# A change to a kernel

A Trainium2 kernel in Tile. Each change is traced through the code before it is run; then its result is given, and at the end why.

## The inputs

From the reference program:

~~~python
D_MODEL = 1024
BATCH = 1
SEQ = 512
DEPTH = 2
N_EVEN = (DEPTH + 1) // 2
N_ODD = DEPTH // 2
RMS_EPS = 1e-6
L2_EPS = 1e-6
D_FF = ((8 * D_MODEL + 3 * 256 - 1) // (3 * 256)) * 256
A_WIDTH = 256
A_CONV = 3
GDN_HEADS = 6
GDN_HEAD_DIM = 128
GDN_WIDTH = GDN_HEADS * GDN_HEAD_DIM
GDN_CONV = 4
GDN_CHUNK = 64
EV_SPLITS = (A_WIDTH, A_WIDTH, A_WIDTH, 3 * GDN_WIDTH, GDN_WIDTH, GDN_HEADS, GDN_HEADS)
EV_IN_COLS = sum(EV_SPLITS)
EV_MIX_WIDTH = A_WIDTH + GDN_WIDTH
RWKV_HEADS = 8
RWKV_HEAD_DIM = 64
RWKV_WIDTH = RWKV_HEADS * RWKV_HEAD_DIM
RWKV_W_LORA = 64
RWKV_A_LORA = 64
RWKV_V_LORA = 32
RWKV_G_LORA = 128
RWKV_LN_EPS = 64e-5
RWKV_SPLITS = (RWKV_WIDTH, RWKV_WIDTH, RWKV_WIDTH, RWKV_W_LORA, RWKV_A_LORA, RWKV_G_LORA)
RWKV_SHIFT_COLS = sum(RWKV_SPLITS)
MLA_HEADS = 8
MLA_NOPE = 64
MLA_ROPE = 32
MLA_V = 64
MLA_QK_DIM = MLA_NOPE + MLA_ROPE
MLA_Q_LORA = 512
MLA_KV_LORA = 256
MLA_WIDTH = MLA_HEADS * MLA_V
MLA_SPLITS = (MLA_Q_LORA, MLA_KV_LORA, MLA_ROPE)
~~~

The reference program's inputs, by name, type and shape:

~~~text
x: float32 [1, 512, 1024]
positions: int32 [1, 512]
norm_mix: float32 [2, 1024]
norm_ffn: float32 [2, 1024]
ffn_w_gu: float32 [2, 1024, 5632]
ffn_w_down: float32 [2, 2816, 1024]
ev_w_in: float32 [1, 1024, 3852]
ev_conv_a: float32 [1, 3, 256]
ev_conv_qkv: float32 [1, 4, 2304]
ev_a_log: float32 [1, 6]
ev_dt_bias: float32 [1, 6]
ev_out_norm: float32 [1, 128]
ev_w_out: float32 [1, 1024, 1024]
od_w_in: float32 [1, 1024, 2592]
od_shift_mu: float32 [1, 1792]
od_w0: float32 [1, 512]
od_w2: float32 [1, 64, 512]
od_a0: float32 [1, 512]
od_a2: float32 [1, 64, 512]
od_g2: float32 [1, 128, 512]
od_k_k: float32 [1, 512]
od_k_a: float32 [1, 512]
od_r_k: float32 [1, 8, 64]
od_lnx_w: float32 [1, 512]
od_lnx_b: float32 [1, 512]
od_vres_w1: float32 [0, 1024, 32]
od_vres_mu: float32 [0, 32]
od_vres_v0: float32 [0, 512]
od_vres_v2: float32 [0, 32, 512]
od_qa_norm: float32 [1, 512]
od_kva_norm: float32 [1, 256]
od_w_uq: float32 [1, 512, 768]
od_w_ukv: float32 [1, 256, 1024]
od_q_ln: float32 [1, 96]
od_k_ln: float32 [1, 96]
od_w_out: float32 [1, 1024, 1024]
~~~

## The kernel

This version passes the check below. Parts that the changes do not touch are left out, as marked.

~~~python
import bisect
import numpy as np
from contextlib import ExitStack
import concourse.bass as bass
import concourse.tile as tile
from concourse import mybir
F32 = mybir.dt.float32
F32R = mybir.dt.float32r
I32 = mybir.dt.int32
AF = mybir.ActivationFunctionType
OP = mybir.AluOpType
AX = mybir.AxisListType
PSUM = bass.MemoryType.PSUM
T = 512
D = 1024
KD = D // 128
D_FF = 2816
KF = D_FF // 128
EPS = 1e-6
EAGER = True
class Plan:
# ... lines 22 to 71 left out
    def when(self, ap, write=False, pe=False):
        name, p0, p1, f0, f1 = self.span(ap)
        t = self.base.get(name, 0.0)
        for u in self.uses.get(name, ()):
            if u[0] < p1 and p0 < u[1] and u[2] < f1 and f0 < u[3]:
                t = max(t, 0.0 if pe and u[6] else u[4], u[5] if write else 0.0)
        return t
    def note(self, outs, ins, t, pe=False):
# ... lines 80 to 82 left out
        for ap in ins:
            name, p0, p1, f0, f1 = self.span(ap)
            l = self.uses.setdefault(name, [])
            hit = False
            for u in l:
                if p0 <= u[0] and u[1] <= p1 and f0 <= u[2] and u[3] <= f1:
                    u[5] = max(u[5], t)
                    hit = hit or u[:4] == [p0, p1, f0, f1]
            if not hit:
                l.append([p0, p1, f0, f1, 0.0, t, False])
            self.last[name] = max(self.last.get(name, 0.0), t)
        for ap in outs:
            name, p0, p1, f0, f1 = self.span(ap)
            l = self.uses.setdefault(name, [])
            l[:] = [u for u in l if not (p0 <= u[0] and u[1] <= p1 and f0 <= u[2] and u[3] <= f1)]
            l.append([p0, p1, f0, f1, t, 0.0, pe])
# ... lines 99 to 114 left out
    def clear(self, ps, t):
        t = max(t, self.base.get(ps.tensor.name, 0.0), self.when(ps, True, True))
        for r0, r1, _ in sorted(self.turns(ps)[1]):
# ... lines 118 to 120 left out
    def place_op(self, e, cost, late, outs, ins):
        t = max([self.when(a) for a in ins] + [self.when(a, True) for a in outs])
        turns = [self.turns(a) for a in (*ins, *outs) if a.space == PSUM]
        while True:
            t, i = self.gap(e, t, cost)
            free = max([w[1] for d, _ in turns for w in d if w[0] <= t] +
                       [r[1] for _, d in turns for r in d if r[2] != e and r[0] < t + cost + late and r[1] > t], default=0.0)
# ... lines 128 to 142 left out
    def product(self, load, cost, out, ins, transpose=False):
        ready = max([self.when(out, True, True)] + [self.when(a) + 0.02 for a in ins])
        writes, reads = self.turns(out)
        at = max(ready, self.now)
        for r0, r1, _ in sorted(reads):
            if r0 < at + cost + 0.1 and r1 > at:
                at = ready = r1
        _, p0, p1, _, _ = self.span(out)
        cols = set(range(p0 // 32, (p1 + 31) // 32))
        alone = bool(cols & self.cols)
        if alone:
            start = max(self.now + 0.027 * (len(self.cols) > len(cols)), max(ready, self.started) + load)
            self.cols, self.now = cols, start + cost
        else:
            start = max(self.started + 0.01, max(ready, self.started) + load / 2)
# ... lines 158 to 210 left out
class Core:
# ... lines 212 to 214 left out
    def __init__(self, ctx, tc, I, O, first):
        self.ctx, self.tc, self.nc, self.I, self.O, self.first = ctx, tc, tc.nc, I, O, first
# ... lines 217 to 223 left out
        self.ps = self.pool(ctx, "ps", space=PSUM)
        self.pp, self.banks = None, {}
        self.V, self.A, self.G = (Engine(self, e, n) for e, n in ((self.nc.vector, "V"), (self.nc.scalar, "A"), (self.nc.gpsimd, "G")))
# ... lines 227 to 240 left out
    def nm(self, s):
        self.n += 1
        return f"{s}_{self.n}"
# ... lines 244 to 263 left out
    def dma(self, out, src):
        t = self.plan.op("D", max(0.46, int(np.prod(out.shape)) * 4 / 3.5e5), 2.0, [out], [src])
        self.emit(t, lambda: self.nc.sync.dma_start(out, src))
# ... lines 267 to 273 left out
    def const(self, name):
        return self.tile(self.con, list(self.I[name].shape), F32, "c_" + name)
    def big(self, dt=F32):
        return self.tile(self.mov, [128, KD, T], dt, "big", 4, typed=True)
# ... lines 278 to 280 left out
    def weight(self, src, kt, m):
        n = kt * m
        part = lambda dt=F32R: self.tile(self.low, [128, 512], dt, "w", 12, typed=True)
        out = []
        for a in range(0, n, 512):
            w = min(512, n - a)
            if isinstance(src, tuple):
                hi, lo = part(), part()
                for t, x in zip((hi, lo), src):
                    self.dma(t[:, :w].bitcast(F32), x[:, a:a + w])
            else:
                raw, hi, lo = part(F32), part(), part()
                self.dma(raw[:, :w], src[:, a:a + w])
# ... lines 294 to 297 left out
    def splits(self, pool):
# ... lines 299 to 309 left out
        for i, (src, to) in enumerate(self.parts):
# ... lines 311 to 319 left out
    def matmul(self, out, lhsT, rhs, **kw):
        m, n = (int(np.prod(x.shape[1:])) for x in (lhsT, rhs))
        t = self.plan.product(m * (2 if rhs.dtype == F32R else 4) / 2400, n * (1 if rhs.dtype == F32R else 4) / 2400 + 0.003, out, [lhsT, rhs])
        self.emit(t, lambda: self.nc.tensor.matmul(out, lhsT, rhs, **kw))
    def transpose(self, out, x, ident):
        t = self.plan.product(0.107, 0.055, out, [x], True)
        self.emit(t, lambda: self.nc.tensor.transpose(out, x, ident))
# ... lines 327 to 345 left out
    def run(self, *streams):
        p, main = self.plan, self.cur
        main.spawned += 1
        self.live = [Stream(s, 0.0, main.key + (main.spawned, i)) for i, s in enumerate(streams)]
        while self.live:
# ... lines 351 to 372 left out
            w = next(e.gen, self)
# ... lines 374 to 378 left out
        if self.first:
            with self.tc.manual_schedule():
                for _, _, instr in sorted(self.ops, key=lambda o: o[:2]):
# ... lines 382 to 387 left out
    def do(self, stream):
        while True:
            try:
                next(stream)
# ... lines 392 to 397 left out
    def copy(self, out, x, scale=None):
        ins = [x] + [scale] * is_ap(scale)
        kw = {} if scale is None else {"scale": scale}
        if self.soonest("tensor_copy", kw, out, ins, (self.A, self.V)) is self.A:
            self.A.activation(out, x, AF.Copy, **kw)
        elif scale is None:
            self.V.tensor_copy(out, x)
        else:
            self.V.tensor_scalar(out, x, scale, None, op0=OP.mult)
# ... lines 407 to 423 left out
        return self.tile(pool, [128, T], F32, slot, n, self.nm(tag + "ps"))
# ... lines 425 to 434 left out
    def rel(self, tag="mm"):
        self.held[tag] -= 1
    def mm(self, ps, w, xs, first=True, last=True, late=False):
        n = len(xs)
        if late:
            for i, ((hi, lo), (xh, _)) in enumerate(zip(w, xs)):
# ... lines 441 to 443 left out
            for i, ((hi, _), (_, xl)) in enumerate(zip(w, xs)):
# ... lines 445 to 448 left out
        for i, ((hi, lo), (xh, xl)) in enumerate(zip(w, xs)):
# ... lines 450 to 454 left out
    def narrow(self, w, xs):
        ps = yield from self.take()
        n = sum(map(len, xs))
        i = 0
        for k, x in enumerate(xs):
# ... lines 460 to 465 left out
    def project(self, src, xs, kt=KD, m=128, tag="mm", late=False):
        if self.live:
            yield from self.lock()
            w = self.weight(src, kt, m)
            ps = (yield from self.take(tag))[:m]
        else:
            ps = self.bank(tag)[:m]
            w = self.weight(src, kt, m)
        yield from self.mm(ps, w, xs, late=late)
        if self.live:
            self.flying -= 1
        return ps
# ... lines 478 to 482 left out
    def norm_begin(self, gain):
# ... lines 484 to 486 left out
        return [(self.xh[:, k], self.xl[:, k]) for k in range(KD)]
# ... lines 488 to 502 left out
    def norm_col(self, sums):
        self.col = col = self.tile(self.act, [128, 8], F32, "rscol", 2)
        self.V.tensor_scalar(col[:, 4:8], sums, 1.0 / D, EPS, op0=OP.mult, op1=OP.add)
        self.G.tensor_tensor(col[:, 0:4], col[:, 4:8], self.mhalf[:, 0:1].to_broadcast([128, 4]), op=OP.pow)
# ... lines 507 to 509 left out
        ps = (yield from self.take(tag)) if self.live else self.bank(tag)
        self.norm_sum(ps)
        return (yield from self.norm_rows(ps, tag))
    def norm_rows(self, ps, tag):
        yield self.col
        for c in range(4):
            self.matmul(ps[:, c * 128:(c + 1) * 128], self.col[:, c:c + 1].to_broadcast([128, 128]), self.ident, start=True, stop=True)
# ... lines 517 to 519 left out
            self.rel(tag)
        return rs, self.col
    def ffn(self, fp, l, xs, xres, more, done):
        I, V, A = self.I, self.V, self.A
        half, ring = KF // 2, KD + 5
        hid = [[t[:, k] for k in range(KD)] for t in (self.big(F32R), self.big(F32R))]
        for part, t in zip(hid, more):
            part += [t[:, k] for k in range(ring - KD)]
        split = self.splits(fp) if l == 0 else iter(())
        for f0 in (0, half):
            hs = []
            for f in range(f0, f0 + half):
                pg = self.do(self.project(I["w_gu"][l, 2 * f], xs, tag="mf"))
                pu = self.do(self.project(I["w_gu"][l, 2 * f + 1], xs, tag="mf"))
                if f == 0:
                    rs, _ = self.do(self.norm_end("mm"))
                g, u, h = self.x2k(), self.x2k(), self.x2k()
                V.tensor_tensor(g, pg, rs[:], op=OP.mult)
                A.activation(g, g, AF.Silu)
                V.tensor_tensor(u, pu, rs[:], op=OP.mult)
                V.tensor_tensor(h, g, u, op=OP.mult)
                hi, lo = (part[f % ring] for part in hid)
                A.activation(hi, h, AF.Copy)
                V.tensor_tensor(lo, h, hi, op=OP.subtract)
# ... lines 544 to 550 stand in the diff
                    self.do(self.mm(ps, w, hs[a:b], first=a == 0, last=b == half))
                V.tensor_tensor(xres[:, c], ps, xres[:, c], op=OP.add)
                if f0:
                    done(c, xres[:, c])
    def even(self, gain, consts):
        tc, I, ident = self.tc, self.I, self.ident
        H, N, U = 6, 4, 24
        self.SLACK, self.plan.LEVEL = 0.52, 0.5
        self.plan.AHEAD = 0.5
        V, A, G, E, PE = self.V, self.A, self.G, self.E, self
        with ExitStack() as ctx:
            gp = self.pool(ctx, "gdn")
            self.phase(ctx, "gdn", mx=3, sc=4)
            take, rel = self.take, self.rel
            def tl(shape, tag, dt=F32, bufs=1):
                return self.tile(gp, [128] + shape, dt, tag, bufs)
            tmp = self.x2k
            def cst(name):
                src = I[name]
                consts[name] = t = tl(list(src.shape)[1:], name)
                return t
            cw, cwa, onorm = cst("conv_qkv"), cst("conv_a"), cst("out_norm")
            alog, dtb = cst("a_log"), cst("dt_bias")
            incl, negm = cst("incl"), cst("negm")
# ... lines 575 to 586 left out
            blk = lambda n: slice(n * 128, (n + 1) * 128)
            rs = oT = yh = yl = None
            zs, done = {}, set()
            ready = lambda *k: lambda: all(x in done for x in k)
            decays = ready(*(("d", h) for h in range(H)))
            x = self.big()
            xh, xl = self.big(F32R), self.big(F32R)
            xs = [(xh[:, k], xl[:, k]) for k in range(KD)]
            sqs = []
            self.fed = 0
            def feed():
                for k in range(KD):
                    self.dma(x[:, k], I["xT"][k])
# ... lines 600 to 607 left out
                for name, t in consts.items():
                    self.dma(t, I[name])
                G.tensor_scalar(cw, cw, 0.5, None, op0=OP.mult)
                done.add("fed")
            def norm():
                nonlocal rs
                p = yield from take("mx")
                for k in range(KD):
                    yield lambda: len(sqs) > k
                    yield sqs[k]
                    for n in range(N):
                        PE.matmul(p[32 * n:32 * n + 32, 0:128], self.ones[:, 0:32], sqs[k][:, blk(n)], start=k == 0, stop=k == KD - 1)
                yield ready("fed")
                self.copy(sqs[0][:, 0:128], p[:, 0:128])
                yield sqs[0][:, 0:128]
                PE.transpose(p[:, 128:256], sqs[0][:, 0:128], ident)
                self.norm_col(p[:, 128:256:32])
                rs, _ = yield from self.norm_rows(p, "mx")
                done.add("rs")
            def gates():
                wb = tmp()[:, 0:256]
                self.dma(wb, I["w_ba"])
                w3 = wb.rearrange("p (k c) -> p k c", c=32)
                V.tensor_tensor(w3, w3, gain[:, :, None].to_broadcast([128, KD, 32]), op=OP.mult)
                ps = yield from self.narrow(wb, [(x[:, k],) for k in range(KD)])
                done.add("ba")
                yield ready("rs")
# ... lines 635 to 639 left out
                for n in range(N):
                    PE.matmul(pt[:, n * 12:(n + 1) * 12], ba[:, blk(n)], self.stack[:, 0:12], start=True, stop=True)
# ... lines 642 to 644 left out
                V.tensor_tensor(gx, tok[:, 6:12], dtb[:, :, None].to_broadcast([128, H, N]), op=OP.add)
# ... lines 646 to 651 left out
                V.scalar_tensor_tensor(g, sp, -1.0, alog[:, :, None].to_broadcast([128, H, N]), op0=OP.mult, op1=OP.mult)
# ... lines 653 to 665 left out
            def decay(h):
                yield ready("g")
                pb = yield from take("mx")
                for n in range(N):
                    u = h * N + n
                    PE.matmul(pb[:, blk(n)], gf[:, u:u + 1].to_broadcast([128, 128]), incl, start=True, stop=True)
                for n in range(N):
                    u = h * N + n
                    V.scalar_tensor_tensor(dm[:, u], pb[:, blk(n)], gc[:, u:u + 1], negm, op0=OP.subtract, op1=OP.min)
# ... lines 675 to 678 left out
            def conv(j):
# ... lines 680 to 683 left out
                ps = yield from self.project(I["w_ev"][j], xs, tag=tag)
                yield ready("rs")
# ... lines 686 to 692 left out
            def squares(x, out, scale, eps):
# ... lines 694 to 697 left out
                for n in range(N):
                    PE.matmul(p[32 * n:32 * n + 32, 0:128], self.ones[:, 0:32], sq[:, blk(n)], start=True, stop=True)
                self.copy(sq[:, 0:128], p[:, 0:128])
                yield sq[:, 0:128]
                PE.transpose(p[:, 128:256], sq[:, 0:128], ident)
                V.tensor_scalar(out, p[:, 128:256:32], scale, eps, op0=OP.mult, op1=OP.add)
                rel("mx")
            def keys(h):
# ... lines 706 to 711 left out
                yield ready(("d", h))
                yield kT[:, h]
                pk = yield from take("sc")
                for n in range(N):
                    PE.matmul(pk[:, blk(n)], kT[:, h, blk(n)], kT[:, h, blk(n)], start=True, stop=True)
                for n in range(N):
                    u = h * N + n
                    V.tensor_tensor_reduce(tl([128], "junk", bufs=2), pk[:, blk(n)], ident, 1.0, 1e-6, OP.mult, OP.add, ssk[:, u:u + 1])
                G.tensor_tensor(R[:, us], ssk[:, us], self.mhalf[:, 0:1].to_broadcast([128, N]), op=OP.pow)
# ... lines 721 to 724 left out
                for n in range(N):
                    u = h * N + n
                    V.scalar_tensor_tensor(L0[:, u], pk[:, blk(n)], r2b[:, u:u + 1], dm[:, u], op0=OP.mult, op1=OP.mult)
                rel("sc")
                done.add(("k", h))
            def inverses():
                nonlocal oT, yh
                yield ready(*(("k", h) for h in range(H)))
                yield from self.invert(L0)
                yield None
                oT, yh = self.big(), self.big(F32R)
                done.add("inv")
            def queries(h):
# ... lines 738 to 744 left out
                for n in range(N):
                    PE.matmul(pk[:, blk(n)], kT[:, h, blk(n)], q0[:, blk(n)], start=True, stop=True)
                for n in range(N):
                    u = h * N + n
                    V.scalar_tensor_tensor(dm[:, u], pk[:, blk(n)], R[:, u:u + 1], dm[:, u], op0=OP.mult, op1=OP.mult)
# ... lines 750 to 752 left out
            def values(h):
# ... lines 754 to 760 left out
                for n in range(N):
                    PE.transpose(pt[:, blk(n)], v0[:, blk(n)], ident)
                V.tensor_tensor(rv[:, h], pt.rearrange("p (n d) -> p n d", d=128),
                                rinv[:, h * N:(h + 1) * N, None].to_broadcast([128, N, 128]), op=OP.mult)
                rel("mx")
                done.add(("v", h))
            def scan(h):
                yield ready("inv", ("v", h), ("q", h))
                S = None
                for n in range(N):
# ... lines 771 to 774 left out
                    if n > 0:
                        yield S, self.clear(p)
                        PE.matmul(p[:, 0:128], kT[:, h, blk(n)], S, start=True, stop=True)
                        rhs = tl([128], "rhs", bufs=4)
                        V.scalar_tensor_tensor(rhs, p[:, 0:128], neg_eg[:, u:u + 1], rv[:, h, n], op0=OP.mult, op1=OP.add)
                    if n < N - 1:
                        PE.transpose(p[:, 256:384], kT[:, h, blk(n)], ident)
                        kt = tl([128], "kt", bufs=8)
                        self.copy(kt, p[:, 256:384])
# ... lines 784 to 787 left out
                    if n < N - 1:
                        V.tensor_scalar(vk, p[:, 128:256], brk[:, u:u + 1], None, op0=OP.mult)
                        yield vk, self.clear(p)
                        PE.matmul(p[:, 256:384], kt, vk, start=True, stop=True)
# ... lines 792 to 797 left out
                    if n > 0:
                        PE.matmul(p[:, 384:512], qT[:, h, blk(n)], Sp, start=True, stop=False)
# ... lines 800 to 807 left out
                yield ready(("z", h), *(("o", h, n) for n in range(N)))
                E.tensor_tensor(oT[:, h], oT[:, h], zs[h], op=OP.mult)
                split(h)
            def turn(h, n, p, o):
                PE.transpose(p[:, 0:128], o, ident)
                self.copy(oT[:, h, blk(n)], p[:, 0:128], onorm[:, 0:1])
# ... lines 814 to 816 left out
            def split(k):
                self.copy(yh[:, k], oT[:, k])
                done.add(("y", k))
            def low():
                nonlocal yl
                yield ready("inv", *(("px", i) for i in range(H + 2)))
                yl = self.big(F32R)
                for k in (6, 7, 0, 1, 2, 3, 4, 5):
                    yield ready(("y", k))
                    E.tensor_tensor(yl[:, k], oT[:, k], yh[:, k], op=OP.subtract)
            def zgate(h):
                ps = yield from self.project(I["w_ev"][18 + h], xs)
# ... lines 829 to 832 left out
                if h >= 4:
                    yield ready(("y", h - 4))
# ... lines 835 to 837 left out
            def convs(j):
                t = []
                for i in (26, 28, 24):
                    ps = yield from self.project(I["w_ev"][i + j], xs)
# ... lines 842 to 854 left out
                split(H + j)
# ... lines 856 to 860 left out
            streams += [kinds[s[0]](int(s[1])) for s in "z0 z1 v0 q0 v1 q1 z2 z3 v2 q2 v3 q3 v4 q4 v5 q5 c0 c1 z4 z5".split()]
            self.run(*streams)
        return [(yh[:, k], yl[:, k]) for k in range(KD)]
    def invert(self, L):
        V, A, G, E, PE = self.V, self.A, self.G, self.E, self
        U = 24
        b1, b2 = self.big(), self.big()
        d, nt, x, tmp = (b1[:, 2 * i:2 * i + 2].rearrange("p k t -> p (k t)").rearrange("p (a b) -> p a b", b=32) for i in range(4))
# ... lines 869 to 876 left out
        for j in range(31):
            m = 31 - j
            sh = [128, m, j + 1]
            E.tensor_tensor(tmp[:, j + 1:, 0:j + 1], nt[:, j + 1:, j:j + 1].to_broadcast(sh),
                            x[:, j:j + 1, 0:j + 1].to_broadcast(sh), op=OP.mult)
# ... lines 882 to 943 left out
    def rope_tables(self):
        I, V, A = self.I, self.V, self.A
        pi = self.x2k(I32)
        pos = I["pos"]
        self.dma(pi, bass.AP(tensor=pos.tensor, offset=pos.offset, ap=[[0, 128], [1, T]]))
        invf = self.const("invf")
        self.dma(invf, I["invf"])
# ... lines 951 to 956 left out
        for i, ph in enumerate((np.pi / 2, 0.0)):
# ... lines 958 to 969 left out
    def rope_turn(self):
        for t, tk in self.rope:
            p = yield from self.take("mx")
            for n in range(4):
                self.transpose(p[:, n * 16:(n + 1) * 16], t[:16, n * 128:(n + 1) * 128], self.ident[:16, :16])
            self.V.tensor_copy(tk, p[:, :64].rearrange("p (n c) -> p n c", c=16))
            self.rel("mx")
    def invert64(self, L, mem):
        V, A, G, E, PE = self.V, self.A, self.G, self.E, self
        d, nt, x, tmp = (mem[:, 1024 * i:1024 * i + 1024].rearrange("p (a b) -> p a b", b=32) for i in range(4))
# ... lines 980 to 990 left out
        for j in range(31):
            m = 31 - j
            sh = [128, m, j + 1]
            E.tensor_tensor(tmp[:, j + 1:, 0:j + 1], nt[:, j + 1:, j:j + 1].to_broadcast(sh),
                            x[:, j:j + 1, 0:j + 1].to_broadcast(sh), op=OP.mult)
# ... lines 996 to 1036 left out
    def odd(self, xs, old, out):
        tc, I, ident = self.tc, self.I, self.ident
        V, A, G, E, PE = self.V, self.A, self.G, self.E, self
        CW = -0.5 * float(np.exp(np.float64(-0.5)))
        with ExitStack() as ctx:
# ... lines 1042 to 1045 left out
            w_od, w_uq, w_ukv, w_oo = (self.ahead[n] for n in ("w_od", "w_uq", "w_ukv", "w_oo"))
# ... lines 1047 to 1053 left out
            def cst(name, tag=None):
                return tl(list(I[name].shape)[1:], tag or name)
# ... lines 1056 to 1062 left out
            def constants():
                for t, n in ((mu, "od_mu"), (vec, "od_vec"), (lora, "lora"), (scan0, "scan0")):
                    self.dma(t, I[n])
                blocks = tmp()[:, 0:128]
                self.dma(sel32, I["sel"][:, 128:320])
                self.dma(blocks, I["sel"][:, 0:128])
# ... lines 1069 to 1076 left out
            pow_ = lambda t, sh: G.tensor_tensor(t, t, self.mhalf[:, 0:1].to_broadcast(sh) if len(sh) == 2 else
                                                 self.mhalf[:, 0:1, None].to_broadcast(sh), op=OP.pow)
            blk = lambda n: slice(n * 128, (n + 1) * 128)
# ... lines 1080 to 1082 left out
            ready = lambda *k: lambda: all(x in done for x in k)
# ... lines 1084 to 1087 left out
            def shifted(i, out, ps=None, tag="mm"):
                if ps is None:
                    ps = yield from self.project(w_od[i], xs, tag=tag)
                    yield ready("rs")
# ... lines 1092 to 1097 left out
            def head():
                nonlocal rs, rscol, maskg, t3
                ps = yield from self.project(w_od[0], xs)
                yield ready("const")
                rs, rscol = yield from self.norm_end("mx")
                yield None
                maskg, t3 = (self.tile(self.act, [128, 128], F32, "diag", 2) for _ in range(2))
                t3 = t3.rearrange("p (n c) -> p n c", c=32)
                self.dma(maskg, I["maskg"])
# ... lines 1107 to 1117 left out
            def lowrank(i0, nt, g0, dst, out):
                acc = tmp()
                for t in range(nt):
                    ps = yield from self.project(w_od[i0 + t], xs)
# ... lines 1122 to 1135 left out
                for c in range(4):
                    PE.matmul(p[:, c:c + 1], acc[:, blk(c)], self.ones[:, :1], start=True, stop=True)
                V.scalar_tensor_tensor(out, p[:, 0:4], 1.0 / (128 * nt), eps8, op0=OP.mult, op1=OP.add)
                rel("mx")
            def kv_in():
                yield ready("rs", "rope")
                gk, gkn = cst("gk"), cst("gkn")
                gq.append(cst("gq"))
                for t, n in ((gk, "gk"), (gkn, "gkn"), (gq[0], "gq")):
                    self.dma(t, I[n])
# ... lines 1146 to 1151 left out
                self.dma(wk, I["w_kr"])
                ps = yield from self.narrow(wk, xs)
# ... lines 1154 to 1158 left out
                for n in range(4):
                    PE.matmul(p[:, 32 * n:32 * n + 32], kr0[:, blk(n)], self.stack, start=True, stop=True)
                kr = tmp()[:, 0:128].rearrange("p (n c) -> p n c", c=32)
                V.tensor_tensor(kr, p[:, 0:128].rearrange("p (n c) -> p n c", c=32), rscol[:, 0:4, None].to_broadcast([128, 4, 32]), op=OP.mult)
                rel("mx")
                t1, t2 = (tmp()[:, 0:128].rearrange("p (n c) -> p n c", c=32) for _ in range(2))
                V.tensor_tensor(t1, kr, kr, op=OP.mult)
                V.tensor_reduce(ssr, t1, axis=AX.X, op=OP.add)
                V.tensor_tensor(kr, kr, gk[:, None, :].to_broadcast([128, 4, 32]), op=OP.mult)
# ... lines 1168 to 1176 left out
            def kv_up():
                yield ready("kv")
                h64 = lambda t: t.rearrange("p (h d) -> p h d", d=64)
                def up(i, n, w, out):
                    ps = yield from take()
                    for t in range(2):
                        (hi, lo), (wh, wl) = ck[t], w[t]
                        yield wh, wl, hi, lo
                        PE.matmul(ps, hi[:, blk(n)], wh, start=t == 0, stop=False)
                        PE.matmul(ps, hi[:, blk(n)], wl, start=False, stop=False)
                        PE.matmul(ps, lo[:, blk(n)], wh, start=False, stop=t == 1)
# ... lines 1188 to 1191 left out
                for n in range(4):
                    s = blk(n)
# ... lines 1194 to 1205 left out
                    for h0 in (0, 4):
                        hs, kh = slice(h0, h0 + 4), tmp()[:, 0:384].rearrange("p (h d) -> p h d", d=96)
                        E.tensor_tensor(kh[:, :, 0:64], h64(kn)[:, hs], rk[:, hs, None].to_broadcast([128, 4, 64]), op=OP.mult)
                        E.tensor_tensor(kh[:, :, 64:96], t3[:, n:n + 1].to_broadcast([128, 4, 32]), rk[:, hs, None].to_broadcast([128, 4, 32]), op=OP.mult)
                        khs.append(kh)
                    def turn(khs, s, n):
                        for h0, kh in zip((0, 4), khs):
                            yield kh
                            p = yield from take("mx")
                            for h in range(4):
                                PE.transpose(p[0:96, blk(h)], kh[:, h], ident)
                            k = tmp()
                            self.copy(k[0:96], p[0:96])
                            self.dma(kd[h0:h0 + 4, :, s].rearrange("h d t -> d h t"), k[0:96].rearrange("p (h t) -> p h t", t=128))
# ... lines 1220 to 1222 left out
                yield ready("qp")
# ... lines 1224 to 1230 left out
            def q_in():
                yield lambda: gq
                yield ready(*(("r", j) for j in range(4)))
# ... lines 1234 to 1237 left out
            def q_up():
                yield ready(("c", 14))
                ropes, sqs = [], []
                pq = yield from take("po")
                def sums():
                    for t in range(6):
                        yield lambda: len(sqs) > t
                        yield sqs[t]
                        for n in range(4):
                            PE.matmul(pq[32 * n:32 * n + 32, 0:128], sel32[:, 32 * t:32 * t + 32], sqs[t][:, blk(n)], start=t == 0, stop=t == 5)
# ... lines 1248 to 1250 left out
                    PE.transpose(pq[:, 128:256], sq, ident)
                    yield ready("cq")
                    V.scalar_tensor_tensor(rq, pq[:, 128:256].rearrange("p (n h) -> p n h", h=32)[:, :, 0:8], 1.0 / 96,
                                           vqs[:, :, None].to_broadcast([128, 4, 8]), op0=OP.mult, op1=OP.add)
# ... lines 1255 to 1259 left out
                for t in range(6):
                    ps = yield from self.project(w_uq[t], cq, kt=4)
# ... lines 1262 to 1266 left out
                    if t < 4:
                        for i in range(2):
                            self.dma(qd[2 * t + i, 0:64], r[64 * i:64 * i + 64])
                    else:
                        ropes.append(r)
                    if t == 0:
                        self.spawn(sums())
# ... lines 1274 to 1276 left out
                for i, op in ((0, OP.subtract), (1, OP.add)):
# ... lines 1278 to 1281 left out
                    self.dma(qd[:, 64 + 16 * i:80 + 16 * i], u1)
            half = (slice(0, 64), slice(64, 128))
            ar, bk, Es, Ws, ths, kfs = ({} for _ in range(6))
            vtok = tl([4, 2, 4, 64], "vtok")
            pcol = tl([8, 4], "pcol")
            def decay(j):
                yield ready("wa", *((("k", j - 2),) if j > 1 else ()))
                yield wa
                s = blk(j)
# ... lines 1291 to 1308 left out
            def keys(j):
                ps = yield from self.project(w_od[2 + j], xs)
                yield ready("rs", ("w", j))
# ... lines 1312 to 1328 left out
                for i, b in enumerate(half):
# ... lines 1330 to 1333 left out
                for n in range(4):
                    PE.matmul(p[32 * n:32 * n + 32, 0:128], sel32[:, 0:32], sq[:, blk(n)], start=True, stop=True)
# ... lines 1336 to 1338 left out
                PE.transpose(p[:, 128:256], ss, ident)
# ... lines 1340 to 1346 left out
                for n in range(4):
                    for i, b in enumerate(half):
                        PE.matmul(p[b, blk(n)], rn[:, 2 * n + i:2 * n + i + 1].to_broadcast([128, 64]), ident, start=True, stop=True)
                V.tensor_tensor(kk0, kk0, p, op=OP.mult)
                rel("mx")
                for i, b in enumerate(half):
                    E.tensor_tensor(bk[j][b, :, 1 - i], ca[b], c64(W)[b], op=OP.mult)
                done.add(("b", j))
            def rest(j):
                yield ready(("k", j))
# ... lines 1357 to 1361 left out
            def values(j):
                yield ready(("r", j))
# ... lines 1364 to 1375 left out
                self.dma(bvd[j], bv)
                yield v
                p = yield from take("mx")
                for n in range(4):
                    PE.transpose(p[:, blk(n)], v[:, blk(n)], ident)
# ... lines 1381 to 1388 left out
            def products(j):
                yield ready(("b", j), ("r", j))
# ... lines 1391 to 1395 left out
                for i in range(2):
                    b = slice(64 * i, 64 * i + 64)
                    for n0 in (0, 4):
                        p = yield from take("mx")
                        for n in range(n0, n0 + 4):
                            PE.matmul(p[:, blk(n - n0)], bk[j][b, n].rearrange("p a c -> p (a c)"), ar[j][b, n].rearrange("p a c -> p (a c)"), start=True, stop=True)
                        V.tensor_tensor(L[j // 2][:, 2 * jj + i, n0:n0 + 4], p.rearrange("p (n c) -> p n c", c=128),
                                        maskg[:, None, :].to_broadcast([128, 4, 128]), op=OP.mult)
                        rel("mx")
                b = bk[j].rearrange("p n a c -> p n (a c)")
                E.tensor_tensor(b, b, pcol[:, :, j:j + 1].to_broadcast([128, 8, 128]), op=OP.mult)
                done.add(("l", j))
            def inverse():
                yield ready(*(("l", j) for j in range(4)))
# ... lines 1410 to 1412 left out
                yh.append(self.big(F32R))
                yl.append(self.big(F32R))
                done.add("out")
            def chain():
                yield ready("inv", *(("v", j) for j in range(4)))
# ... lines 1418 to 1428 left out
                def ahead(n):
                    pb = yield from take("pb")
                    for j in range(4):
                        yield bk[j][:, n]
                        PE.transpose(pb[:, blk(j)], bk[j][:, n].rearrange("p a c -> p (a c)"), ident)
# ... lines 1434 to 1437 left out
                    for i, b in enumerate(half):
                        self.copy(w[b, i], vtok[half[n % 2], n // 2, i].rearrange("p j d -> p (j d)"))
                    return bt, w
                def group_norm(n, yt):
# ... lines 1442 to 1445 left out
                    E.tensor_tensor(y3, y3, st[:, 0:8, None].to_broadcast([128, 8, 64]), op=OP.subtract)
# ... lines 1447 to 1451 left out
                    E.tensor_tensor(y3, y3, st[:, 8:16, None].to_broadcast([128, 8, 64]), op=OP.mult)
                    yield yt
                    pz = yield from take("pb")
                    for j in range(4):
                        PE.transpose(pz[:, blk(j)], yt[:, blk(j)], ident)
                    for j in range(4):
                        z = zs[j][:, 64 * n - 64:64 * n + 64]
                        for b, out, x in ((half[0], slice(0, 128), slice(0, 128)), (half[1], *half), (half[1], *half[::-1])):
                            self.affine(z[b, out], pz[b, blk(j)][:, x], lw_[b, j:j + 1], lb_[b, j:j + 1])
# ... lines 1461 to 1463 left out
                for n in range(8):
# ... lines 1465 to 1467 left out
                    for h, (j, i) in enumerate(heads):
                        PE.matmul(pu[half[1 - i], c64_(j)], Lh(j, i)[half[i], n, 0:64], w[half[i], i, c64_(j)], start=h < 2, stop=n == 0 and h > 5)
                    if n > 0:
                        yield H, self.clear(pu)
                        for h, (j, i) in enumerate(heads):
                            PE.matmul(pu[half[1 - i], c64_(j)], ar[j][half[i], n, 0], H[half[i], j], start=False, stop=h > 5)
                    V.tensor_copy(rhs, pu[:, 0:256])
                    if 0 < n < 7:
                        E.tensor_tensor(Hn, H, pcol[:, n, :, None].to_broadcast([128, 4, 64]), op=OP.mult)
                    yield rhs, self.clear(pu)
                    for j, i in heads:
                        PE.matmul(pu[half[1 - i], 256 + 64 * j:320 + 64 * j], Lh(j, i)[half[1 - i], n, 0:64], rhs[half[1 - i], c64_(j)], start=True, stop=True)
                    for i in range(2):
                        self.copy(w[half[1 - i], i], pu[half[1 - i], 256:512], -1.0)
                    if n < 7:
                        nxt = yield from ahead(n + 1)
                    if n < 7:
                        yield w, bt, self.clear(pq)
                        for j, i in heads:
                            PE.matmul(pq[half[i], c64_(j)], bt[:, 128 * j + 64 * i:128 * j + 64 * i + 64], w[:, i, c64_(j)], start=True, stop=True)
# ... lines 1488 to 1493 left out
                    o = (half[n % 2], half[1 - n % 2])
                    if n > 0:
                        for h, (j, i) in enumerate(heads):
                            PE.matmul(py[o[i], c64_(2 * j + i)], ar[j][half[i], n, 1], H[half[i], j], start=h < 2, stop=False)
                    for h, (j, i) in enumerate(heads):
# ... lines 1499 to 1502 left out
                        self.spawn(group_norm(n, yt))
                for _ in range(3):
                    rel("p")
                self.banks.update(mx=2, po=2, p=0, qk=2)
                for j in range(4):
                    bv = tmp()
                    self.dma(bv, bvd[j])
                    yield ready("out", *(("y", n) for n in (1, 3, 5, 7)))
                    E.tensor_tensor(bv, bv, zs[j], op=OP.add)
                    pg = yield from take("mx")
                    PE.matmul(pg, g2[0][:, blk(j)], gd, start=True, stop=True)
                    V.tensor_tensor(bv, bv, pg, op=OP.mult)
                    rel("mx")
                    self.copy(yh[0][:, j], bv)
                    E.tensor_tensor(yl[0][:, j], bv, yh[0][:, j], op=OP.subtract)
                done.add("rec")
            def early():
                yield ready("rec")
                ys = [(yh[0][:, k], yl[0][:, k]) for k in range(4)]
                for c in range(KD):
                    x = tmp()
                    self.dma(x, old[c])
                    ps = yield from self.project(w_oo[c], ys, kt=4)
# ... lines 1526 to 1531 stand in the diff
                g2.append(cst("g2", "c1"))
                self.dma(g2[0], I["g2"])
            def ropes():
                yield ready(*(("w", j) for j in range(4)))
                yield from self.rope_turn()
                done.add("rope")
            yh, yl = [], []
            def attention():
                yield ready("q", "vt", *(("kh", n) for n in range(4)), *(("w", j) for j in range(4)))
                maska = cst("maska", "c0")
                self.dma(maska, I["maska"])
                flying = []
                def item(hp, n, qk, po):
                    s, w = blk(n), (n + 1) * 128
                    sms = []
                    for i in range(2):
                        yield qk[i]
                        p = yield from take("qk")
                        PE.matmul(p[:, 0:w], qk[i][0][0:96, s], qk[i][1][0:96, 0:w], start=True, stop=True)
                        h, sm = 2 * hp + i, self.x2k(full=True)
                        mx = sm[:, T:]
                        V.tensor_tensor_reduce(sm[:, 0:w], p[:, 0:w], maska[:, 384 - 128 * n:512], 1.0, -3e38, OP.add, OP.max, mx[:, 0:1])
                        rel("qk")
                        V.tensor_tensor(mx[:, 1:2], mx[:, 0:1], nrq[:, n, h:h + 1], op=OP.mult)
                        A.activation(sm[:, 0:w], sm[:, 0:w], AF.Exp, scale=rq[:, n, h:h + 1], bias=mx[:, 1:2], accum_out=sums[hp][:, 2 * n + i:2 * n + i + 1])
                        sms.append(sm)
                    for sm in sms:
                        yield sm
                        pt = yield from take("mx")
                        for m in range(n + 1):
                            PE.transpose(pt[:, blk(m)], sm[:, blk(m)], ident)
                        self.copy(sm[:, 0:w], pt[:, 0:w])
                        rel("mx")
# ... lines 1565 to 1577 stand in the diff
                        for i, b in enumerate(half):
                            h = 2 * hp + i
                            PE.matmul(po[b, s], vt[m][:, 64 * h:64 * h + 64], sms[i][:, blk(m)], start=m == 0, stop=m == n)
                    flying.pop()
                    left[hp] -= 1
                    if left[hp]:
                        return
                    r = shares[hp]
                    yield ready("out")
                    for c in (slice(0, 256), slice(256, 512)):
                        V.tensor_tensor(r[:, c], po[:, c], r[:, c], op=OP.mult)
# ... lines 1589 to 1594 stand in the diff
                    po = yield from take("po")
                    sums.append(tl([8], "rkc", bufs=2))
                    qk = []
                    for h in (2 * hp, 2 * hp + 1):
                        yield None
                        qk.append((f(), f()))
                        self.dma(qk[-1][0][0:96], qd[h])
                        self.dma(qk[-1][1][0:96], kd[h])
                    for n in range(4):
                        yield lambda: len(flying) < 4
                        flying.append(0)
                        self.spawn(item(hp, n, qk, po))
# ... lines 1607 to 1613 stand in the diff
    r = np.arange(128)
    sel = np.zeros((128, 320), np.float32)
    sel[:, :128] = r[:, None] // 64 == r[None, :] // 64
    for t in range(6):
        sel[r, 128 + 32 * t + (2 * t + r // 64 if t < 4 else r // 16)] = 1
    incl = (r[:, None] <= r[None, :]).astype(np.float32)
    return {
        "ident": np.eye(128, dtype=np.float32),
        "ones": np.ones((128, 128), np.float32),
        "stack": np.tile(np.eye(32, dtype=np.float32), (4, 1)),
        "mhalf": np.full((128, 1), -0.5, np.float32),
        "incl": incl,
        "invf": np.tile((10000.0 ** (-np.arange(0, 32, 2, dtype=np.float32) / np.float32(32))).astype(np.float32), 8).reshape(128, 1),
        "sel": sel,
        "maskg": np.where(r[None, :] < 64, r[:, None] % 64 < r[None, :] % 64, r[:, None] % 64 <= r[None, :] % 64).astype(np.float32),
        "scan0": np.ascontiguousarray(np.broadcast_to((np.arange(T) % 64 != 0).astype(np.float32), (128, T))),
        "maska": np.concatenate([np.zeros((128, 384), np.float32), np.where(r[None, :] > r[:, None], -1e30, 0.0).astype(np.float32)], axis=1),
        "negm": np.where(incl > 0, 0.0, -1e30).astype(np.float32),
    }
def layout(i):
    c = np.ascontiguousarray
    rep = lambda a: c(np.broadcast_to(a, (128,) + a.shape))
    o = {}
    x = np.asarray(i["x"])
    o["xT"] = c(x[0].T.reshape(KD, 128, T))
    for n in ("norm_mix", "norm_ffn"):
        a = np.asarray(i[n])
        o[n] = c(a.reshape(2, KD, 128).transpose(2, 0, 1).reshape(128, 2 * KD))
    a = np.asarray(i["ffn_w_gu"])
    o["w_gu"] = c(a.reshape(2, KD, 128, 2, KF, 128).transpose(0, 4, 3, 2, 1, 5).reshape(2, 2 * KF, 128, KD * 128))
    a = np.asarray(i["ffn_w_down"])
    o["w_down"] = c(a.reshape(2, KF, 128, KD, 128).transpose(0, 3, 2, 1, 4).reshape(2, KD, 128, KF * 128))
    w = np.asarray(i["ev_w_in"])[0]
    ab, ac, ah, q, k, v, z, ba = np.split(w, [256, 512, 768, 1536, 2304, 3072, 3840], axis=1)
    o["w_ev"] = lay_cols(np.concatenate([k, q, v, z, ab, ac, ah], axis=1), 30)
    o["w_ba"] = c(np.pad(ba.reshape(KD, 128, 12), ((0, 0), (0, 0), (0, 20))).transpose(1, 0, 2).reshape(128, 256))
# ... lines 1650 to 1661 left out
    o["w_kr"] = c(w[:, kr].reshape(KD, 128, 32).transpose(1, 0, 2).reshape(128, 256))
    o["od_mu"] = c(np.concatenate([mu[s] for s in cols]).reshape(14, 128).T)
    vec = [np.asarray(i["od_" + n])[0].reshape(512) for n in ("w0", "a0", "k_k", "k_a", "r_k", "lnx_w", "lnx_b")]
    o["od_vec"] = c(np.stack(vec).reshape(28, 128).T)
    o["lora"] = c(np.concatenate([np.asarray(i["od_w2"])[0], np.asarray(i["od_a2"])[0]]))
    o["g2"] = c(np.asarray(i["od_g2"])[0])
    qa, kva, ql, kl = (np.asarray(i["od_" + n])[0] for n in ("qa_norm", "kva_norm", "q_ln", "k_ln"))
    o["gq"] = c(np.concatenate([qa.reshape(4, 128), kva.reshape(2, 128), np.tile(ql[:64], 8).reshape(4, 128),
                                np.tile(ql[64:80], 8)[None], np.tile(ql[80:96], 8)[None]]).T)
    o["gkn"] = c(np.tile(kl[:64], 8).reshape(4, 128).T)
    o["gk"] = rep(kl[64:96])
    h = np.arange(8)[:, None] * 96
    perm = np.concatenate([(h + np.arange(a, b)[None]).reshape(-1) for a, b in ((0, 64), (64, 80), (80, 96))])
    u = np.asarray(i["od_w_uq"])[0][:, perm]
    o["w_uq"] = c(u.reshape(4, 128, 6, 128).transpose(2, 1, 0, 3).reshape(6, 128, 512))
    u = np.asarray(i["od_w_ukv"])[0].reshape(2, 128, 8, 2, 64)
    o["w_ukv"] = c(u.transpose(3, 1, 0, 2, 4).reshape(2, 128, 1024))
    u = np.asarray(i["od_w_out"])[0]
    o["w_oo"] = lay_cols(np.concatenate([u[512:], u[:512]]), 8)
    o["pos"] = c(np.asarray(i["positions"]).reshape(1, T))
    return o
def build(tc, I, O):
    program(tc, I, O, program(tc, I, O, None))
def program(tc, I, O, first):
    with ExitStack() as ctx:
        c = Core(ctx, tc, I, O, first)
# ... lines 1688 to 1694 stand in the diff
        def mixer_out(fp, l, w, ys, old):
            more = [c.tile(fp, [128, 5, T], F32R, "hid", 2) for _ in range(2)]
            xres = c.tile(fp, [128, KD, T], F32, "xres")
            xs = c.norm_begin(gf[:, KD * l:KD * l + KD])
            for k in range(KD):
                ps = c.do(c.project(w[k], ys, kt=len(ys), tag="mf", late=k < 2))
                x = c.tile(fp, [128, T], F32, "xold", 2)
                c.dma(x, old[k])
                c.V.tensor_tensor(xres[:, k], ps, x, op=OP.add)
                c.norm_add(k, xres[:, k])
            return xres, xs, more
        gm, c.ident, c.ones, c.mhalf, c.stack, gf = (c.const(n) for n in ("norm_mix", "ident", "ones", "mhalf", "stack", "norm_ffn"))
        c.dma(gm, I["norm_mix"])
        c.G.memset(c.ones, 1.0)
        c.A.activation(c.mhalf, c.ones[:, 0:1], AF.Copy, scale=-0.5)
        ys = c.even(gm[:, 0:KD], {"ident": c.ident, "stack": c.stack, "norm_ffn": gf})
        with ExitStack() as fx:
            fp = c.pool(fx, "ffn0")
            c.phase(fx, "ffn0", mf=6)
            xres, xs, more = mixer_out(fp, 0, I["w_eo"], ys, I["xT"])
            c.rope_tables()
            nxt = []
            def done(k, x):
                if k == 0:
                    nxt.append(c.norm_begin(gm[:, KD:2 * KD]))
                c.norm_add(k, x)
                c.dma(resid[k], x)
            c.ffn(fp, 0, xs, xres, more, done)
        xs = nxt[0]
        ys = c.odd(xs, resid, part)
# ... lines 1725 to 1731 stand in the diff
    import concourse.bacc as bacc
    from concourse.bass_utils import run_bass_kernel_spmd as _run
    arrays = {**layout(inputs), **shape_constants()}
    nc = bacc.Bacc("TRN2", target_bir_lowering=False, num_devices=1)
    I = {n: nc.dram_tensor("in_" + n, a.shape, mybir.dt.from_np(a.dtype), kind="ExternalInput").ap() for n, a in arrays.items()}
    O = {"outT": nc.dram_tensor("out_0", (KD, 128, T), F32, kind="ExternalOutput").ap()}
    with tile.TileContext(nc, schedule_with_timeline_sim=True) as tc:
        build(tc, I, O)
    r = _run(nc, [{"in_" + n: a for n, a in arrays.items()}], core_ids=[0])
    return np.ascontiguousarray(r.results[0]["out_0"].reshape(D, T).T)[None]
~~~

## The check

Each version is built for the chip and then run in the instruction-level simulator with its race detector on. The run must end, and the outputs must be finite and agree with the reference within bounds. A version can fail by a data race, a semaphore race, a deadlock, NaN or inf, wrong values, a read of memory that it has not written, or a refusal by the build. The simulator fills memory that was never written with NaN and refuses most reads of bytes that still belong to an earlier tile. Tile gives a tile its slot at its first write; tiles of one tag take their slots in the order in which the code first writes them, while other ready work may be reordered; a deadlock over slots is found when the kernel is built.

## Change 1, to the kernel above

~~~diff
--- before.py
+++ after.py
@@ -544,7 +544,8 @@
                 hs.append((hi, lo))
                 next(split, None)
             for c in range(KD):
-                next(split, None)
+                for _ in range(2 if f0 else 1):
+                    next(split, None)
                 ps = self.bank("mf")
                 for a, b in ((0, 8), (8, half)):
                     w = self.weight(I["w_down"][l, c][:, (f0 + a) * 128:(f0 + b) * 128], b - a, 128)
@@ -1526,6 +1527,15 @@
                     V.tensor_tensor(x, ps, x, op=OP.add)
                     rel()
                     self.dma(out[c], x)
+                yield ready(("att", 0), ("att", 1))
+                ys = [(yh[0][:, k], yl[0][:, k]) for k in (4, 5)]
+                for c in range(KD):
+                    x = tmp()
+                    self.dma(x, out[c])
+                    ps = yield from self.project(w_oo[KD + c], ys, kt=2)
+                    V.tensor_tensor(x, ps, x, op=OP.add)
+                    rel()
+                    self.dma(out[c], x)
             g2, zs = [], []
             def gate_weights():
                 yield ready(*(("w", j) for j in range(4)))
@@ -1565,13 +1575,13 @@
                     begun[hp] += 1
                     if begun[hp] == 4:
                         V.reciprocal(sums[hp], sums[hp])
-                        yield sums[hp]
+                        r = shares[hp] = tmp()
+                        V.tensor_copy(r.rearrange("p (a d) -> p a d", d=64), sums[hp][:, :, None].to_broadcast([128, 8, 64]))
+                        yield r
                         ps = yield from take("mx")
                         for q in range(4):
-                            for i, b in enumerate(half):
-                                PE.matmul(ps[b, blk(q)], sums[hp][:, 2 * q + i:2 * q + i + 1].to_broadcast([128, 64]), ident, start=True, stop=True)
-                        shares[hp] = tmp()
-                        self.copy(shares[hp], ps)
+                            PE.transpose(ps[:, blk(q)], r[:, blk(q)], ident)
+                        self.copy(r, ps)
                         rel("mx")
                     yield sms
                     for m in range(n + 1):
@@ -1589,6 +1599,7 @@
                         self.copy(yh[0][:, 4 + hp, c], r[:, c])
                         E.tensor_tensor(yl[0][:, 4 + hp, c], r[:, c], yh[0][:, 4 + hp, c], op=OP.subtract)
                     rel("po")
+                    done.add(("att", hp))
                 left, begun, shares = [4] * 4, [0] * 4, [None] * 4
                 sums = []
                 for hp in range(4):
@@ -1607,7 +1618,7 @@
             self.run(constants(), chain(), inverse(), head(), *(products(j) for j in range(4)),
                      *(prep(j) for j in range(4)), *(values(j) for j in range(4)), gate_weights(), ropes(), kv_in(), q_in(), kv_up(), gd_in(), q_up(), attention(), early())
         self.sets = 2
-        return [(yh[0][:, k], yl[0][:, k]) for k in range(4, 8)]
+        return [(yh[0][:, k], yl[0][:, k]) for k in (6, 7)]
 def lay_cols(w, n):
     return np.ascontiguousarray(w.reshape(KD, 128, n, 128).transpose(2, 1, 0, 3).reshape(n, 128, KD * 128))
 def shape_constants():
@@ -1688,7 +1699,7 @@
         resid, part = (c.dr.tile([KD, 128, T], F32, name=n) for n in ("resid", "part"))
         c.ahead = {}
         for n, srcs in (("w_od", [I["w_od"][i] for i in range(20)]), ("w_ukv", [I["w_ukv"][i] for i in range(2)]),
-                        ("w_uq", [I["w_uq"][i] for i in range(6)]), ("w_oo", [I["w_oo"][i][:, 512:1024] for i in range(KD)])):
+                        ("w_uq", [I["w_uq"][i] for i in range(6)]), ("w_oo", [I["w_oo"][i][:, 512:1024] for i in range(KD)] + [I["w_oo"][i][:, 0:256] for i in range(KD)])):
             to = [tuple(c.dr.tile([128, x.shape[1]], F32, name=f"{n}{p}{i}") for p in "hl") for i, x in enumerate(srcs)]
             c.ahead[n] = to
             c.parts += zip(srcs, to)
@@ -1725,7 +1736,7 @@
         with ExitStack() as fx:
             fp = c.pool(fx, "ffn1")
             c.phase(fx, "ffn1", mf=6)
-            xres, xs, more = mixer_out(fp, 1, [I["w_oo"][k][:, 0:512] for k in range(KD)], ys, part)
+            xres, xs, more = mixer_out(fp, 1, [I["w_oo"][k][:, 256:512] for k in range(KD)], ys, part)
             c.ffn(fp, 1, xs, xres, more, lambda k, x: c.dma(O["outT"][k], x))
     return c
 def kernel(**inputs):
~~~

### Trace

1. Hunks in order.
 - `ffn` second half: `next(split, None)` is called twice per `c` when `f0` is nonzero.
 - `early`: waits for `("att", 0)` and `("att", 1)`, then runs 8 trips that read `out[c]` into a `tmp()` tile, project `yh/yl[:, 4..5]` with `w_oo[KD + c]`, and write `out[c]` back. Tags touched: "mm", "w", `tmp`.
 - `item`: the reciprocal sums are spread into a `tmp()` tile, transposed four times into an "mx" bank and copied back over that tile.
 - `item` end: adds `("att", hp)` to `done`.
 - `odd` returns k = 6, 7 only.
 - `program`: 8 more `w_oo` parts of 256 columns, with their DRAM tiles.
 - `mixer_out` for layer 1 takes columns 256:512.

2. Split count. Are all parts written before they are read? Before, parts = 20 + 2 + 6 + 8 = 36, and calls = 22 (one per f) + 8 + 8 = 38. After, parts = 44 and calls = 22 + 8 + 16 = 46. The surplus stays at 2, so a generator that lags by up to two trips finishes as before. Its body is left out. The iterator is made only when `l == 0`, and for l = 1 `next(iter(()), None)` returns None, so the extra call is harmless. The new parts come last in `c.parts` because the "w_oo" entry is last in the tuple.

3. Names and shapes of the parts. `to` uses `x.shape[1]`, which is 256 for the new sources, and names `w_ooh8`..`w_ool15`, none of which collides with indices 0..7. `c.ahead["w_oo"]` has 16 tuples, so `w_oo[KD + c]` reaches 8..15. The first loop still uses 0..7, the 512:1024 columns. The splitter already receives rows of 1024 and 512; how it cuts 256 is in left-out lines.

4. `weight` with kt = 2, m = 128: n = 256, and the loop makes one trip with a = 0, w = 256. The tuple path loads `t[:, :256]` from `x[:, 0:256]`, inside a [128, 512] tile and inside the source. For layer 1, `I["w_oo"][k][:, 256:512]` also has 256 columns and takes the raw path. A partial chunk is a normal case for this loop: the down projection's second call passes b - a = 3, 384 columns. No unwritten columns are implied.

5. Are weights paired with the right rows? `lay_cols` puts row block k at columns k*128, and `layout` concatenates `u[512:]` first, so columns 0:512 are the attention rows in order hp 0..3. `item` writes `yh[0][:, 4 + hp]`. Thus k = 4, 5 belong to columns 0:256 and k = 6, 7 to 256:512. The recurrent rows keep 512:1024. Each block is summed exactly once: in `early` first loop, `early` second loop, and `mixer_out`. `kt=len(ys)` becomes 2 and agrees with `ys`. The late path of `mm` enumerates `zip(w, xs)` and takes n from `len(xs)`, so two terms replace four.

6. Who writes `yh[:, 4]`, `yl[:, 4]` before the second loop? `done.add(("att", hp))` stands after the loop over both halves c and after `rel("po")`, and only in the item that finds `left[hp]` zero. All columns 0:512 have been recorded by then. The token means recorded and not finished, but the matmul planner takes `self.when(a)` over its operands and Tile tracks the reads, so PE waits on the writers.

7. `out[c]` in DRAM: trip c writes `part[c]` in the first loop, then the second loop reads it, adds, and writes it again. The Trainium skill's DMA page warns that two DMAs through one queue are not ordered and that the reader needs the earlier completion semaphore. Is there one? `part` is a tile of the DRAM pool `c.dr`, so its RAW and WAR edges are Tile's. `self.dma` plans with `[out], [src]`, so the emission order by planned time puts the read after the write: `when` returns at least `u[4]`, the write's end, and for the rewrite also `u[5]`, the read's end. The rewrite additionally depends on x, which the read filled. Trip 0, trip 4 and trip 7 touch different c, so nothing crosses. `mixer_out` reads `part` after `run` returns, hence after the last writes are recorded.

8. New broadcast copy in `item`. `sums[hp]` is [128, 8], and `[:, :, None].to_broadcast([128, 8, 64])` matches r viewed as (a d) with a = 8, d = 64, 512 columns in all. Both operands are fp32 SBUF on VectorE, a legal copy. r is filled completely, so no NaN reaches the transposes. The reciprocal that feeds it is on the same engine; the Vector page says the DRAIN does not make a same-engine read-after-write safe, so a wait is needed. Tile generates it from the overlap on `sums[hp]`.

9. Values. Column 64*(2q + i) + d of r holds `sums[token, 2q+i]`. Transposing block q gives row 64i + d, column token of `ps[:, blk(q)]`. The old matmul wrote into `ps[b, blk(q)]`, with b = half[i], the broadcast sum against `ident`: the same numbers in the same places. q = 0 uses a = 0, 1; q = 2 uses 4, 5; q = 3 uses 6, 7.

10. PSUM. Four fp32 transposes fill 4 * 128 = 512 columns, one bank. Each overwrites its own block and nothing accumulates, so cleared bits are harmless. `self.copy(r, ps)` reads the whole bank after all four, before `rel("mx")`. It overwrites r after PE has read it: a WAR which `when(a, True)` and Tile order. It may land on ScalarE or VectorE, both of which may read PSUM.

11. Could another item read `shares[hp]` while it still holds the unfinished spread? The final read needs `left[hp] == 0`, and the item that spread r decrements `left` only after its copy is recorded. So the reader always follows the copy. The name r is local to each generator, and the finishing item rebinds it from `shares[hp]`.

12. Deadlock through tokens? `early` waits on att 0 and 1; attention items wait on "out", "qk", "po", "mx" and on `flying`, none of which `early` sets. `early` holds no "mm" bank at its wait, since `rel()` and the DMA precede it, and `project` has lowered `flying` again. No cycle.

13. Slots of `tmp`. r is now taken before `take("mx")`, so it lives slightly longer. The 8 later trips of `early` add `tmp()` tiles while hp 2 and 3 still hold sms and shares. Could the ring come round to a live tile? One x is live per trip, the same as in the first loop, and r remains one tile per hp. The ring's size and its choice of slot are in left-out lines, so the total cannot be formed. This stays a possible weakness without a printed line that makes it fail.

14. Weighing. Index pairing, part counts, shapes, PSUM use and token order all close. The riskiest new access is the read-back of `out[c]` from DRAM; it closes on `self.dma`'s `[out], [src]` and Tile's tracking of `part`. What remains is the unseen slot ring behind `tmp` and the unseen splitter at 256 columns. A pass is the forecast, with a slot deadlock as the leading alternative.

Verdict before the run: it passes the check (chance of passing: 83 in 100).

### Result

The version passed the check.

## Why change 1 passed

A near version produced NaN or inf:

~~~text
NonfiniteError: w_ooh10_2836 has 32768 nan elements, 100%
~~~

From that version to this one:

~~~diff
--- before.py
+++ after.py
@@ -545,5 +545,6 @@
                 next(split, None)
             for c in range(KD):
-                next(split, None)
+                for _ in range(2 if f0 else 1):
+                    next(split, None)
                 ps = self.bank("mf")
                 for a, b in ((0, 8), (8, half)):
@@ -1575,11 +1576,11 @@
                     if begun[hp] == 4:
                         V.reciprocal(sums[hp], sums[hp])
-                        yield sums[hp]
+                        r = shares[hp] = tmp()
+                        V.tensor_copy(r.rearrange("p (a d) -> p a d", d=64), sums[hp][:, :, None].to_broadcast([128, 8, 64]))
+                        yield r
                         ps = yield from take("mx")
                         for q in range(4):
-                            for i, b in enumerate(half):
-                                PE.matmul(ps[b, blk(q)], sums[hp][:, 2 * q + i:2 * q + i + 1].to_broadcast([128, 64]), ident, start=True, stop=True)
-                        shares[hp] = tmp()
-                        self.copy(shares[hp], ps)
+                            PE.transpose(ps[:, blk(q)], r[:, blk(q)], ident)
+                        self.copy(r, ps)
                         rel("mx")
                     yield sms
~~~

The change could most easily have broken at the eight new `w_oo` parts, which `early` reads through `self.project(w_oo[KD + c], ys, kt=2)`. Their DRAM tiles are filled only as the layer-0 `ffn` advances `split` with `next(split, None)`.

The parts number 20 + 2 + 6 + 16 = 44. With one call per trip the calls are 22 + 8 + 8 = 38, enough for the old 36 parts but not for 44. The line `for _ in range(2 if f0 else 1):` adds eight calls in the second half, which makes 46.

The near version lacked that line. Its message names `w_ooh10_2836` with 32768 elements, all NaN. That is 128 × 256, the shape of a new part, and the tile named by `f"{n}{p}{i}"` with i = 10. Memory never written holds NaN in the simulator.

In order, `w_oo` index 10 is part 28 + 11 = 39. That is the first part that 38 calls leave unfilled if each call finishes one part. The body of `splits` is left out, but the message fits that rate.

The near version also differed in the share block, but that block touches no `w_oo` tile. The deciding rule is the code's count together with the simulator's fill.

On a chip. No chip run of this version is shown, and a pass in the simulator leaves that open.

The trace in hindsight. Step 2 decided it: 44 parts against 46 calls, where 38 calls would have fallen short. The recount gives the same numbers.



Step 2 rested on the left-out body of `splits` for how much one call does, and step 3 on it for the 256-column cut. The pass settles both for the simulator. Step 13 left the `tmp` ring open; the pass shows that the build found no slot deadlock there. Step 14 named the read-back of `out[c]` as the riskiest access, while the near version failed at the parts' fill, which step 2 had closed.

To carry over. When a change lengthens a list that a generator works off between other instructions, count the calls that advance the generator against the new length, since parts left over are read unwritten.
